# A change to a kernel

A Trainium2 kernel in Tile for eight cores. Each change is traced through the code before it is run; then its result is given, and at the end why.

## The inputs

From the reference program:

~~~python
D_MODEL = 1024
BATCH = 1
SEQ = 512
DEPTH = 1
D_MIX = D_MODEL
D_ATTN = D_MIX // 2
D_POOL = D_MIX - D_ATTN
HEAD_DIM = 64
ATTN_HEADS = D_ATTN // HEAD_DIM
DILATED_PATTERNS = ((128, 1), (512, 4), (2048, 16))
WBLK = 128
POOL_WINDOWS = (2, 4, 8, 16)
N_POOL_GROUPS = len(POOL_WINDOWS)
POOL_GROUP_DIM = D_POOL // N_POOL_GROUPS
PEER_HEADS = 8
N_KEYS = 128
N_EXPERTS = N_KEYS * N_KEYS
PEER_TOPK = 16
PEER_QDIM = 256
PEER_HALF = PEER_QDIM // 2
TOKEN_CHUNK = 128
EPS = 1e-6
NEG = -1e30
kernel_name = "hymba_dilated_pool_peer_block"
_drawn_inputs = setup_float32
def setup_float32(seed: int = 0) -> dict:
    key = jax.random.key(0)
    ks = jax.random.split(key, 13)
    f32 = jnp.float32
    x = jax.random.normal(ks[0], (BATCH, SEQ, D_MODEL), f32)
    norm_mix = 1.0 + 0.1 * jax.random.normal(ks[1], (DEPTH, D_MODEL), f32)
    w_in = jax.random.normal(ks[2], (DEPTH, D_MODEL, 3 * D_ATTN + D_POOL), f32) * D_MODEL ** -0.5
    w_pool = jax.random.normal(ks[3], (DEPTH, N_POOL_GROUPS, POOL_GROUP_DIM, POOL_GROUP_DIM), f32) * POOL_GROUP_DIM ** -0.5
    pool_scale = 1.0 + 0.1 * jax.random.normal(ks[4], (DEPTH, D_POOL), f32)
    w_out = jax.random.normal(ks[5], (DEPTH, D_MIX, D_MODEL), f32) * D_MIX ** -0.5
    norm_ffn = 1.0 + 0.1 * jax.random.normal(ks[6], (DEPTH, D_MODEL), f32)
    w_query = jax.random.normal(ks[7], (DEPTH, D_MODEL, PEER_HEADS * PEER_QDIM), f32) * D_MODEL ** -0.5
    sub_keys = jax.random.normal(ks[8], (DEPTH, PEER_HEADS, 2, N_KEYS, PEER_HALF), f32) * PEER_HALF ** -0.5
    expert_u = jax.random.normal(ks[9], (DEPTH, N_EXPERTS, D_MODEL), f32) * D_MODEL ** -0.5
    expert_v = jax.random.normal(ks[10], (DEPTH, N_EXPERTS, D_MODEL), f32) * PEER_TOPK ** -0.5
    norm_final = 1.0 + 0.1 * jax.random.normal(ks[11], (D_MODEL,), f32)
    return {"x": x, "norm_mix": norm_mix, "w_in": w_in, "w_pool": w_pool, "pool_scale": pool_scale,
            "w_out": w_out, "norm_ffn": norm_ffn, "w_query": w_query, "sub_keys": sub_keys,
            "expert_u": expert_u, "expert_v": expert_v, "norm_final": norm_final}
def setup_float32(seed=0):
    import zlib
    import numpy as np
    out = dict(_drawn_inputs(seed))
    spreads = {}
    factors = {}
    for name, (base, spread) in spreads.items():
        noise = np.random.default_rng([zlib.crc32(name.encode()), seed]).standard_normal(out[name].shape)
        drawn = base * np.exp(spread * noise) if base else spread * noise
        out[name] = __import__('jax').numpy.asarray(drawn.astype(out[name].dtype))
    for name, factor in factors.items():
        out[name] = (out[name] * factor).astype(out[name].dtype)
    return out
def setup_inputs():
    return {k: jnp.asarray(v).astype(jnp.bfloat16) for k, v in setup_float32(0).items()}
~~~

## The kernel

This version passes the check below.

~~~python
import numpy as np
import ml_dtypes
from concourse import mybir, bass
BF = mybir.dt.bfloat16
F32 = mybir.dt.float32
I32 = mybir.dt.int32
ALU = mybir.AluOpType
ACTF = mybir.ActivationFunctionType
RSQRT = ACTF.Abs_reciprocal_sqrt
AX = mybir.AxisListType
ALL = ("core_a", "core_b", "hbm")
NEG = -1e30
EPS = 1e-6
bf = ml_dtypes.bfloat16
def input_shard_spec():
    return {
        "expert_u": (None, ALL, None),
        "expert_v": (None, ALL, None),
        "w_query": (None, None, ALL),
        "sub_keys": (None, ALL, None, None, None),
    }
def _consts():
    q = np.arange(128)[:, None]
    k = np.arange(128)[None, :]
    def lnc(off):
        d = q - k + 128 * off
        c = ((d >= 0) & (d <= 128)).astype(int) + ((d >= 0) & (d % 4 == 0)) + ((d >= 0) & (d % 16 == 0))
        m = np.where(c > 0, np.log(np.maximum(c, 1)), NEG).astype(np.float32)
        hi = m.astype(bf)
        lo = np.where(c > 0, m - hi.astype(np.float32), 0.0).astype(bf)
        return hi, lo
    m0, m1, m2 = lnc(0), lnc(1), lnc(2)
    mask = np.concatenate([np.concatenate([m2[x], m1[x], m0[x]], 1) for x in range(2)], 1)
    p = np.arange(128)
    sel = (p[:, None] % 16 == np.arange(16)[None, :]).astype(np.float32)
    pat = np.concatenate([(p[:, None] // 8) == (p[None, :] // 8), (p[:, None] // 4) == (p[None, 0:64] // 4)], 1) / 1024.0
    code = np.broadcast_to(np.array([a * 16 + b for a, b in _cand()], np.float32), (128, 50))
    cb = np.concatenate([sel.astype(bf), pat.astype(bf), code.astype(bf)], 1)
    bands = np.zeros((8, 128, 288), np.float32)
    inv = np.zeros((8, 64, 129), np.float32)
    for c in range(8):
        w = (2, 4, 8, 16)[c // 2]
        s = np.arange(128)[:, None]
        t = np.arange(128)[None, :]
        band = ((t - s >= 0) & (t - s < w)).astype(np.float32)
        eye = np.eye(128)
        bands[c, :, 0:128] = band - eye * np.minimum(t + 1, w)
        bands[c, :, 128:256] = band - eye * w
        bands[c, :, 256:272] = (t + 128 - s < w)[:, 0:16]
        bands[c, :, 272:288] = p[:, None] == 16 * c + np.arange(16)[None, :]
        inv[c, :, 0:128] = 1.0 / np.minimum(np.arange(128) + 1, w)
        inv[c, :, 128] = 1.0 / w
    return mask.astype(bf), cb, bands.astype(bf), inv
def _cand():
    out = [(0, b) for b in range(16)]
    out += [(a, 0) for a in range(1, 16)]
    out += [(1, b) for b in range(1, 8)]
    out += [(2, b) for b in range(1, 5)]
    out += [(3, b) for b in range(1, 4)]
    out += [(4, b) for b in range(1, 3)]
    out += [(a, 1) for a in range(5, 8)]
    return out
def kernel(tc, ins, outs):
    nc = tc.nc
    V, S, P, T = nc.vector, nc.scalar, nc.gpsimd, nc.tensor
    G8 = [list(range(8))]
    mask_n, cb_n, bands_n, inv_n = _consts()
    mask_d = nc.inline_tensor(mask_n, name="c_mask")
    cb_d = nc.inline_tensor(cb_n, name="c_bf")
    bands_d = nc.inline_tensor(bands_n, name="c_band")
    inv_d = nc.inline_tensor(inv_n, name="c_inv")
    SYNC = mybir.DependencyInfo(mybir.DependencyClass.Sync, mybir.DependencyReason.DATA)
    stream = []
    def paced(depth, **kw):
        d = nc.sync.dma_start(**kw)
        if len(stream) >= depth:
            tc.add_manual_dep(d.ins, stream[-depth].ins.name, SYNC, reason="pace the weight stream")
        stream.append(d)
        return d
    ET = mybir.EngineType
    with tc.sbuf_pool(name="sb", bufs=1) as sb, tc.psum_pool(name="ps", bufs=1) as ps, \
            tc.manual_schedule(engines={ET.PE, ET.Activation, ET.DVE, ET.Pool, ET.SP}):
        def bank(dt, n, name, tag="b", bufs=5):
            return ps.tile([128, n], dt, name=name, tag=tag, bufs=bufs)
        def after(d, instr):
            tc.add_manual_dep(d.ins, instr.ins.name, SYNC, reason="hold the weight stream")
        x = sb.tile([128, 4, 1024], BF, name="x", tag="t8", bufs=3)
        xv = ins["x"][0].rearrange("(a p) d -> p a d", p=128)
        ident_t = sb.tile([128, 128], BF, name="ident")
        ident = ident_t[:]
        vec = sb.tile([20, 128], BF, name="vec")
        nc.sync.dma_start(out=x[:, 0, :], in_=xv[:, 0, :])
        nc.sync.dma_start(out=x[:, 1, :], in_=xv[:, 1, :])
        nc.scalar.dma_start(out=vec[0:8], in_=ins["norm_mix"][0].rearrange("(a p) -> a p", p=128))
        nc.sync.dma_start(out=x[:, 2, :], in_=xv[:, 2, :])
        pid = nc.sync.partition_id()
        win = sb.tile([128, 8, 4, 64], BF, name="win", tag="s4")
        wv = ins["w_in"][0].rearrange("(a p) (k c) -> p a k c", p=128, k=4)
        for k in range(4):
            if k == 2:
                nc.sync.dma_start(out=x[:, 3, :], in_=xv[:, 3, :])
            nc.sync.dma_start(out=win[:, :, k, :], in_=wv[:, :, k, bass.ds(pid * 64, 64)])
        mask_t = sb.tile([128, 768], BF, name="mask")
        nc.sync.dma_start(out=mask_t[:], in_=mask_d[:, :])
        mask = mask_t[:]
        bands = sb.tile([128, 288], BF, name="bands", tag="bands", bufs=1)
        inv = sb.tile([128, 129], F32, name="inv", tag="inv", bufs=1)
        epst = sb.tile([128, 1], F32, name="epst")
        V.memset(epst[:], EPS)
        diagc = sb.tile([128, 128], I32, name="diagc")
        P.iota(diagc[:], pattern=[[1, 128]], base=0, channel_multiplier=-1)
        dummy = sb.tile([128, 1], F32, name="dummy")
        def preload(func):
            S.activation(out=dummy[:], in_=epst[:], func=func)
        preload(RSQRT)
        wrm = sb.tile([128, 512], BF, name="wrm")
        V.memset(wrm[:], 0.0)
        V.tensor_scalar(ident, diagc[:], 0, None, op0=ALU.is_equal)
        def stir(n):
            pw = bank(F32, 512, "pw")
            for _ in range(n):
                T.matmul(pw[:], wrm[:, 0:128], wrm[:], start=True, stop=True)
        stir(5)
        onesf_t = sb.tile([128, 128], F32, name="onesf")
        V.memset(onesf_t[:], 1.0)
        onesf = onesf_t[:]
        onesb_t = sb.tile([128, 128], BF, name="onesb")
        V.memset(onesb_t[:], 1.0)
        onesb = onesb_t[:]
        qsc = sb.tile([128, 1], F32, name="qsc")
        V.memset(qsc[0:64], 0.125)
        V.memset(qsc[64:128], 1.0)
        kz = sb.tile([128, 512], BF, name="kz", tag="kz", bufs=1)
        V.memset(kz[64:128], 0.0)
        wpool = sb.tile([128, 4, 2, 128], BF, name="wpool", tag="wpool", bufs=1)
        smalls = [(vec[8:16], ins["norm_ffn"][0].rearrange("(a p) -> a p", p=128)),
                  (vec[16:20], ins["pool_scale"][0].rearrange("(a p) -> a p", p=128)),
                  (bands[:], bands_d[bass.ds(pid, 1), :, :].rearrange("o p f -> (o p) f")),
                  (inv[64:128], inv_d[bass.ds(pid, 1), :, :].rearrange("o p f -> (o p) f"))]
        big = []
        wo = []
        for c in range(2):
            w = sb.tile([128, 4, 1024], BF, name="w4", tag="w4", bufs=4)
            for g in range(2):
                r = c * 512 + g * 256
                big.append((w[:, 2 * g:2 * g + 2], ins["w_out"][0, r:r + 256].rearrange("(h p) d -> p h d", p=128)))
            wo += [w[:, r, :] for r in range(4)]
        woa, wop = wo[0:4], wo[4:8]
        big.insert(2, (wpool[64:128], ins["w_pool"][0].rearrange("g (h p) d -> p g h d", h=2)))
        dg = sb.tile([128, 4, 128], F32, name="dg", tag="un", bufs=3)
        u0 = sb.tile([128, 2, 1024], BF, name="un", tag="un", bufs=3)
        big.insert(3, (u0[:], ins["expert_u"][0].rearrange("(a p) c -> p a c", p=128)[:, 0:2, :]))
        for n, (o, i) in enumerate(big):
            paced(3, out=o, in_=i)
            for o, i in smalls[2 * n:2 * n + 2]:
                nc.sync.dma_start(out=o, in_=i)
        vecT = sb.tile([128, 20], BF, name="vecT")
        gmix, gffn, pscale = vecT[:, 0:8], vecT[:, 8:16], vecT[:, 16:20]
        ss = sb.tile([128, 4], F32, name="ss")
        rstd = sb.tile([128, 4], F32, name="rstd")
        xT = sb.tile([128, 8, 512], BF, name="xT", tag="t8", bufs=3)
        winb = sb.tile([128, 8, 256], BF, name="winb", tag="g4", bufs=4)
        def fold(E, k):
            E.tensor_tensor(winb[:, :, k * 64:(k + 1) * 64], win[:, :, k, :],
                            gexp[:], op=ALU.mult)
        def root(a0, a1):
            S.activation(out=rstd[:, a0:a1], in_=ss[:, a0:a1], func=RSQRT, scale=1.0 / 1024, bias=epst[:])
        prb = [bank(F32, 256, "prb") for _ in range(2)]
        def diag(a):
            S.mul(dg[:, a, :], ident, rstd[:, a:a + 1])
        def rowscale(a):
            T.matmul(prb[a // 2][:, a % 2 * 128:a % 2 * 128 + 128], onesf, dg[:, a, :], start=True, stop=True)
        def square(a):
            sq = sb.tile([128, 1024], BF, name="sq", tag="s2", bufs=4)
            S.activation(out=sq[:], in_=x[:, a, :], func=ACTF.Square, accum_out=ss[:, a:a + 1])
        pvec = ps.tile([128, 20], BF, name="pvec", tag="f", bufs=1)
        T.transpose(pvec[:, 0:8], vec[0:8], ident[0:8, 0:8])
        V.tensor_copy(gmix, pvec[:, 0:8])
        gexp = sb.tile([128, 8, 64], BF, name="gexp", tag="s2", bufs=4)
        V.tensor_copy(gexp[:], gmix.unsqueeze(2).to_broadcast([128, 8, 64]))
        def tokens(a):
            pt = ps.tile([128, 8, 128], BF, name="pt", tag="t", bufs=2)
            for k in range(8):
                T.transpose(pt[:, k, :], x[:, a, k * 128:(k + 1) * 128], ident)
            V.tensor_copy(xT[:, :, a * 128:(a + 1) * 128], pt[:])
        for a in range(3):
            tokens(a)
            square(a)
            if a == 1:
                fold(V, 0)
                root(0, 2)
                diag(0)
                diag(1)
        fold(V, 1)
        rowscale(0)
        rowscale(1)
        square(3)
        root(2, 4)
        diag(2)
        tokens(3)
        V.tensor_scalar(dg[:, 3, :], ident, rstd[:, 3:4], None, op0=ALU.mult)
        fold(V, 2)
        fold(V, 3)
        P.memset(wpool[0:64], 0.0)
        pqk = bank(F32, 512, "pqk")
        def qk(c, k0, k1):
            for k in range(k0, k1):
                T.matmul(pqk[:, c], winb[:, k, 0:128], xT[:, k, c], start=(k == 0), stop=(k == 7))
        rb = sb.tile([128, 512], F32, name="rb", tag="s2", bufs=4)
        c3, c4 = slice(0, 384), slice(384, 512)
        qk(c3, 0, 8)
        qk(c4, 0, 3)
        S.copy(rb[:, 0:256], prb[0][:])
        rowscale(2)
        rowscale(3)
        S.copy(rb[:, 256:512], prb[1][:])
        qk(c4, 3, 8)
        qT = sb.tile([128, 512], BF, name="qT", tag="qT", bufs=1)
        preload(ACTF.Exp)
        for c in (slice(0, 256), slice(256, 512)):
            V.scalar_tensor_tensor(kz[0:64, c], pqk[64:128, c], 1.0, rb[64:128, c], op0=ALU.mult, op1=ALU.mult)
        for c in (slice(384, 512), slice(0, 384)):
            V.scalar_tensor_tensor(qT[:, c], pqk[:, c], qsc[:], rb[:, c], op0=ALU.mult, op1=ALU.mult)
        ORD = (3, 2, 1, 0)
        psc, mx, den, pe, pn, ptp, pT = [[None] * 4 for _ in range(7)]
        prob = sb.tile([128, 8, 512], BF, name="prob", tag="t8", bufs=3)
        def masks(a):
            n = (a + 1) * 128
            psc[a] = bank(F32, 512, "psc")
            m = min(n, 384)
            for x in range(2):
                T.matmul(psc[a][:, n - m:n], ident, mask[:, x * 384 + 384 - m:x * 384 + 384], start=(x == 0), stop=False)
                if a == 3:
                    T.matmul(psc[a][:, 0:128], ident, mask[:, x * 384:x * 384 + 128], start=False, stop=False)
        def score(a):
            n = (a + 1) * 128
            T.matmul(psc[a][:, 0:n], qT[:, a * 128:(a + 1) * 128], kz[:, 0:n], start=False, stop=True)
        def peak(a):
            n = (a + 1) * 128
            mx[a] = sb.tile([128, 1], F32, name="mx", bufs=4)
            V.tensor_reduce(mx[a][:], psc[a][:, 0:n], axis=AX.X, op=ALU.max, negate=True)
        def expo(a):
            n = (a + 1) * 128
            pe[a] = prob[:, a]
            den[a] = sb.tile([128, 1], F32, name="den", bufs=4)
            S.activation(out=pe[a][:, 0:n], in_=psc[a][:, 0:n], func=ACTF.Exp, bias=mx[a][:], accum_out=den[a][:])
        msend = sb.tile([128, 8, 4, 16], BF, name="msend")
        po = [None] * 4
        sends = []
        def norm(a):
            n = (a + 1) * 128
            pn[a] = prob[:, 4 + a]
            V.reciprocal(den[a][:], den[a][:])
            d = V.tensor_scalar(pn[a][:, 0:n], pe[a][:, 0:n], den[a][:], None, op0=ALU.mult)
            return d
        def spread(a):
            ptp[a] = ps.tile([128, 4, 128], BF, name="ptp", tag="t", bufs=2)
            for b in range(a + 1):
                T.transpose(ptp[a][:, b, :], pn[a][:, b * 128:(b + 1) * 128], ident)
        def flip(a):
            pT[a] = prob[:, a].rearrange("p (b q) -> p b q", b=4)
            V.tensor_copy(pT[a][:, 0:a + 1, :], ptp[a][:, 0:a + 1, :])
        def windows(pwin, a0, a1):
            if a0 == 0:
                T.matmul(pwin[:, 0, :], vz[:, 0, :], bands[:, 0:128], start=True, stop=True)
            for a in range(max(a0, 1), a1):
                T.matmul(pwin[:, a, :], vz[:, a, :], bands[:, 128:256], start=True, stop=False)
                T.matmul(pwin[:, a, 0:16], vz[:, a - 1, :], bands[:, 256:272], start=False, stop=True)
        def window123(pwin):
            S.mul(msend[64:128, :, 1:4, :].rearrange("p s a j -> p a s j"),
                  pwin[64:128, 1:4, :].rearrange("p a (s j) -> p a s j", j=16), inv[64:128, 128:129])
        def window0(pwin):
            sends.append(V.tensor_tensor(msend[64:128, :, 0, :], pwin[64:128, 0, :].rearrange("p (s j) -> p s j", j=16),
                                         inv[64:128, 0:128].rearrange("p (s j) -> p s j", j=16), op=ALU.mult))
        def attend(a):
            if a % 2:
                po[a] = bank(F32, 256, "po")
            p_ = po[a | 1][:, a % 2 * 128:a % 2 * 128 + 128]
            for b in range(a + 1):
                T.matmul(p_, vz[:, b, :], pT[a][:, b, :], start=(b == 0), stop=(b == a))
            if a % 2 == 0:
                sends.append(S.copy(msend[0:64, :, a:a + 2, :].rearrange("p s a j -> p a s j"),
                                    po[a | 1][0:64, :].rearrange("p (a s j) -> p a s j", a=2, j=16)))
        vz = sb.tile([128, 4, 128], BF, name="vz")
        pvz = [ps.tile([128, 2, 128], F32, name="pvz", tag="f", bufs=1), None]
        def values(a):
            for k in range(8):
                T.matmul(pvz[a // 2][:, a % 2, :], xT[:, k, a * 128:(a + 1) * 128], winb[:, k, 128:256],
                         start=(k == 0), stop=(k == 7))
        def scale_values(a):
            S.mul(vz[:, a, :], pvz[a // 2][:, a % 2, :], rstd[:, a:a + 1])
        masks(3)
        masks(2)
        masks(1)
        pvz[1] = ps.tile([128, 2, 128], F32, name="pvz2", tag="b", bufs=5)
        score(3)
        peak(3)
        expo(3)
        masks(0)
        score(2)
        peak(2)
        expo(2)
        score(1)
        peak(1)
        expo(1)
        score(0)
        values(0)
        values(1)
        scale_values(0)
        scale_values(1)
        values(2)
        norm(3)
        peak(0)
        expo(0)
        norm(2)
        spread(3)
        values(3)
        scale_values(2)
        scale_values(3)
        flip(3)
        spread(2)
        norm(1)
        flip(2)
        norm(0)
        pwin = ps.tile([128, 4, 128], F32, name="pwin", tag="f", bufs=1)
        windows(pwin, 0, 2)
        spread(1)
        windows(pwin, 2, 4)
        window123(pwin)
        flip(1)
        spread(0)
        attend(3)
        flip(0)
        attend(2)
        attend(1)
        window0(pwin)
        attend(0)
        uv = ins["expert_u"][0].rearrange("(a p) c -> p a c", p=128)
        vv = ins["expert_v"][0].rearrange("(a p) c -> p a c", p=128)
        un = []
        def load_u(g, dep=None, depth=2):
            u = sb.tile([128, 2, 1024], BF, name="un", tag="un", bufs=3)
            d = paced(depth, out=u[:], in_=uv[:, 2 * g:2 * g + 2, :])
            if dep is not None:
                after(d, dep)
            un.append(u)
        un.append(u0)
        u1 = sb.tile([128, 2, 1024], BF, name="un", tag="un", bufs=3)
        un.append(u1)
        paced(3, out=u1[:, 0, 0:512], in_=uv[:, 2, 0:512])
        after(paced(3, out=u1[:, 0, 512:1024], in_=uv[:, 2, 512:1024]), sends[-1])
        paced(5, out=u1[:, 1], in_=uv[:, 3, :])
        keys = sb.tile([128, 2, 128], BF, name="keys")
        wq = sb.tile([128, 8, 256], BF, name="wq")
        paced(4, out=wq[:], in_=ins["w_query"][0].rearrange("(a p) c -> p a c", p=128))
        u34 = sb.tile([128, 4, 1024], BF, name="u34", tag="t8", bufs=3)
        ud = []
        def load_ud(g, u=None, dep=None, depth=2):
            if u is None:
                u = sb.tile([128, 2, 1024], BF, name="ud", tag="un", bufs=3)[:]
            for q in range(4):
                kw = dict(out=u[32 * q:32 * q + 32].rearrange("p a (e c) -> p (a e) c", e=4),
                          in_=ins["expert_u"][0][g * 256:(g + 1) * 256, q * 256:(q + 1) * 256].rearrange("(a p) c -> p a c", p=32))
                if q == 0:
                    d = paced(depth, **kw)
                    if dep is not None:
                        after(d, dep)
                else:
                    d = nc.sync.dma_start(**kw)
                    if q == 3:
                        stream[-1] = d
            ud.append(u)
            return d
        load_u(2, None, 3)
        identf = sb.tile([128, 128], F32, name="identf")
        P.tensor_copy(identf[:], ident)
        mrecv = sb.tile([128, 8, 64], BF, name="mrecv")
        pieces = ((0, 2, 1), (2, 4, 15), (4, 8, 18))
        halls = [sb.tile([128, 8, b - a, 64], BF, name=f"hall{a}") for a, b, _ in pieces]
        def hall(k, n=1):
            i = min(k // 2, 2)
            return halls[i][:, :, k - 2 * i:k - 2 * i + n, :]
        lrecv = sb.tile([128, 192], BF, name="lrecv")
        gx = [sb.tile([128, 8, 16, 16], BF, name=f"gx{t}") for t in range(4)]
        yrecv = [sb.tile([128, 8, 128], BF, name=f"yr{t}") for t in range(3)]
        ylast = [sb.tile([128, 768 if h == 0 else 256], BF, name=f"yl{h}") for h in range(2)]
        frecv = [sb.tile([128, 8, 128], BF, name=f"fr{t}") for t in range(3)]
        fr3 = sb.tile([64, 8, 256], BF, name="fr3")
        frecv += [fr3[0:32], fr3[32:64]]
        shared = [mrecv[:], lrecv[:]] + [h[:] for h in halls] + [g[:] for g in gx] + [y[:] for y in yrecv + ylast] + [f[:] for f in frecv]
        with tc.collective(replica_groups=G8, shared_outs=shared, sems=19) as cc:
            cc.remote_dma_broadcast_einops(mrecv[:], msend[:].rearrange("p s t j -> p s (t j)"),
                                           remote_sem=cc.sems[0], rearrange="R p S f -> S p R f")
            cc.wait_inc(cc.sems[0], 16, acquire=[mrecv[:]])
            iotab = sb.tile([128, 128, 16], BF, name="iotab")
            P.iota(iotab[:], pattern=[[1, 128], [0, 16]], base=0, channel_multiplier=0, allow_small_or_imprecise_dtypes=True)
            iota16 = sb.tile([128, 16, 16], BF, name="iota16")
            P.iota(iota16[:], pattern=[[1, 16], [0, 16]], base=0, channel_multiplier=0, allow_small_or_imprecise_dtypes=True)
            uT = sb.tile([128, 16, 8, 128], BF, name="uT")
            def flop_u(e, tag="t"):
                pu = ps.tile([128, 8, 128], BF, name="pu", tag=tag, bufs=2 if tag == "t" else 5)
                for k in range(8):
                    T.transpose(pu[:, k, :], un[e // 2][:, e % 2, k * 128:(k + 1) * 128], ident)
                return pu
            def keep_u(e, pu, E):
                (V.tensor_copy if E is V else S.copy)(uT[:, e], pu[:])
            def prep_u(e, E, tag="t"):
                keep_u(e, flop_u(e, tag), E)
            pv2 = ps.tile([128, 20], BF, name="pv2", tag="t", bufs=2)
            T.transpose(pv2[:], vec[:], ident[0:20, 0:20])
            V.tensor_copy(vecT[:, 8:20], pv2[:, 8:20])
            pxo = ps.tile([128, 8, 64], F32, name="pxo", tag="t", bufs=2)
            for k in range(8):
                for a in range(4):
                    T.matmul(pxo[:, k, a * 16:(a + 1) * 16], x[:, a, k * 128:(k + 1) * 128], bands[:, 272:288], start=True, stop=True)
            xoT = sb.tile([128, 8, 64], BF, name="xoT")
            V.tensor_copy(xoT[:], pxo[:])
            groups = ((0, 4), (4, 7), (7, 8))
            preload(RSQRT)
            px2s = [bank(F32, 64 * (k1 - k0), "px2") for k0, k1 in groups]
            prep_u(0, S)
            pmx = bank(F32, 256, "pmx")
            for g in range(4):
                for h in range(2):
                    T.matmul(pmx[:, g * 64:(g + 1) * 64], wpool[:, g, h, :], mrecv[:, 2 * g + h, :],
                             start=(h == 0), stop=(h == 1))
            mpair = sb.tile([128, 4, 64], BF, name="mpair")
            mr = mrecv[0:64].rearrange("p (g h) t -> p g h t", h=2)
            for h in range(2):
                V.tensor_copy(mpair[64 * h:64 * h + 64], mr[:, :, h, :])
            mixT = sb.tile([128, 4, 64], BF, name="mixT")
            V.tensor_tensor(mixT[:], pmx[:].rearrange("p (g t) -> p g t", g=4),
                            pscale.unsqueeze(2).to_broadcast([128, 4, 64]), op=ALU.mult)
            x2T = sb.tile([128, 8, 64], F32, name="x2T")
            sqT = sb.tile([128, 8, 64], BF, name="sqT")
            x2g = sb.tile([128, 8, 64], F32, name="x2g", tag="s2", bufs=4)
            def px2(k):
                g = 0 if k < 4 else 1 if k < 7 else 2
                return px2s[g][:, (k - groups[g][0]) * 64:(k - groups[g][0] + 1) * 64]
            def proj_a(k):
                for r in range(4):
                    T.matmul(px2(k), woa[r][:, k * 128:(k + 1) * 128], mpair[:, r, :], start=(r == 0 and k < 4), stop=False)
            def proj_p(k):
                for g in range(4):
                    T.matmul(px2(k), wop[g][:, k * 128:(k + 1) * 128], mixT[:, g, :], start=False,
                             stop=(g == 3 and k not in (4, 5)))
            def sums(g):
                ks = slice(*groups[g])
                v = px2s[g][:].rearrange("p (k t) -> p k t", t=64)
                if g == 0:
                    V.tensor_tensor(x2T[:, ks], v, xoT[:, ks], op=ALU.add)
                    v = x2T[:, ks]
                S.activation(out=sqT[:, ks], in_=v, func=ACTF.Square)
                V.tensor_tensor(x2g[:, ks], v, gffn[:, ks].unsqueeze(2).to_broadcast([128, groups[g][1] - groups[g][0], 64]), op=ALU.mult)
            def keep_sums(g):
                V.tensor_copy(x2T[:, slice(*groups[g])], px2s[g][:].rearrange("p (k t) -> p k t", t=64))
            proj_a(0)
            for g in (1, 2):
                T.matmul(px2s[g][:], ident, xoT[:, groups[g][0]:groups[g][1], :], start=True, stop=False)
            for k in (4, 5, 6, 7):
                proj_a(k)
            proj_p(0)
            proj_p(4)
            for k in (1, 2, 3):
                proj_a(k)
                proj_p(k)
            for k in (5, 6, 7):
                proj_p(k)
            sums(0)
            sums(1)
            sums(2)
            pu1 = flop_u(1)
            pss = bank(F32, 64, "pss")
            for k in range(8):
                T.matmul(pss[:], onesb, sqT[:, k, :], start=(k == 0), stop=(k == 7))
            r2 = sb.tile([128, 64], F32, name="r2")
            S.activation(out=r2[:], in_=pss[:], func=RSQRT, scale=1.0 / 1024, bias=epst[:])
            hfT = sb.tile([128, 8, 64], BF, name="hfT", tag="qT", bufs=1)
            for (k0, k1, sem), hp in zip(pieces, halls):
                h_done = V.tensor_tensor(hfT[:, k0:k1], x2g[:, k0:k1], r2[:].unsqueeze(1).to_broadcast([128, k1 - k0, 64]), op=ALU.mult)
                cc.remote_dma_broadcast_einops(hp[:].rearrange("p r k t -> p r (k t)"),
                                               hfT[:, k0:k1].rearrange("p k t -> p (k t)"),
                                               remote_sem=cc.sems[sem], repeat="R p f -> S p R f")
                cc.wait_inc(cc.sems[sem], 16, acquire=[hp[:]])
            keep_u(1, pu1, V)
            prep_u(2, S)
            prep_u(3, V, "b")
            def flip_u(e):
                V.transpose(out=uT[:, e].rearrange("p k (a c) -> p a k c", a=4),
                            in_=ud[e // 2 - 3][:, e % 2].rearrange("p (a k c) -> p a k c", a=4, k=8))
            sc = sb.tile([128, 4, 2, 128], I32, name="sc", tag="s4")
            keep_sums(1)
            keep_sums(2)
            prep_u(4, S, "b")
            prep_u(5, V)
            preload(ACTF.Gelu)
            load_ud(3, u34[:, 0:2, :], h_done, 3)
            load_ud(4, u34[:, 2:4, :], None, 3)
            paced(2, out=keys[:], in_=ins["sub_keys"][0, 0].rearrange("p k c -> k p c"))
            load_ud(5, depth=4)
            cb = sb.tile([128, 258], BF, name="cb")
            paced(3, out=cb[:], in_=cb_d[:, :])
            keyc_t = sb.tile([128, 128], I32, name="keyc")
            P.iota(keyc_t[:], pattern=[[1, 128]], base=0, channel_multiplier=0)
            keyc = keyc_t[:]
            code_t = sb.tile([128, 50], I32, name="code")
            P.tensor_copy(code_t[:], cb[:, 208:258])
            code = code_t[:]
            pat_t = sb.tile([128, 192], F32, name="pat")
            P.tensor_copy(pat_t[:], cb[:, 16:208])
            pat = [pat_t[:, 0:128], pat_t[0:64, 128:192]]
            sel_t = sb.tile([128, 4, 16, 4], BF, name="sel")
            P.memset(sel_t[:], 0.0)
            for kk in range(4):
                P.tensor_copy(sel_t[:, kk, :, kk], cb[:, 0:16])
            sel = sel_t[:].rearrange("p a j k -> p a (j k)")
            qr = sb.tile([128, 2, 4, 128], BF, name="qr", tag="s2", bufs=4)
            pqs = [bank(F32, 512, "pq") for _ in range(2)]
            for k0, k1, _ in pieces:
                for p_ in range(2):
                    for k in range(k0, k1):
                        T.matmul(pqs[p_][:], wq[:, k, p_ * 128:(p_ + 1) * 128], hall(k)[:, :, 0, :], start=(k == 0), stop=(k == 7))
            for p_ in range(2):
                pq = pqs[p_]
                qr_done = S.copy(qr[:, p_].rearrange("p t (r j) -> p r t j", r=8),
                       pq[:].rearrange("p (r t j) -> p r t j", r=8, t=4))
            hallp = sb.tile([128, 4, 8, 2, 64], BF, name="hallp", tag="t8", bufs=3)
            for g in range(4):
                for q in range(4):
                    d = (nc.sync if q % 2 else nc.gpsimd).dma_start(
                        out=hallp[32 * g:32 * g + 32, q].rearrange("p r h t -> p r (h t)"),
                        in_=hall(2 * g, 2)[32 * q:32 * q + 32].rearrange("p r h t -> p r (h t)"))
                    if g == q == 0:
                        after(d, qr_done)
            for g in range(6, 8):
                load_ud(g)
            vt = []
            for g in range(8):
                if g % 2 == 0:
                    w = sb.tile([128, 4, 1024], BF, name="w4", tag="w4", bufs=4)
                h = g % 2 * 2
                paced(2, out=w[:, h:h + 2], in_=vv[:, 2 * g:2 * g + 2, :])
                vt += [w[:, h, :], w[:, h + 1, :]]
            gfin4 = sb.tile([64, 256], BF, name="gfin4")
            paced(2, out=gfin4[:], in_=ins["norm_final"].rearrange("(k c) -> k c", k=4).unsqueeze(0).to_broadcast([16, 4, 256]))
            gfin = sb.tile([128, 128], BF, name="gfin")
            paced(2, out=gfin[:], in_=ins["norm_final"].rearrange("(k c) -> k c", k=8).unsqueeze(0).to_broadcast([16, 8, 128]))
            act = [sb.tile([128, 8, 4, 128], BF, name="act", tag="t8", bufs=3) for _ in range(2)]
            def hidden(e):
                pa = bank(F32, 512, "pa")
                for k in range(8):
                    T.matmul(pa[:], uT[:, e, k, :], hall(k)[:, :, 0, :] if e < 6 else hallp[:, k % 4, :, k // 4, :], start=(k == 0), stop=(k == 7))
                S.activation(out=act[e // 8][:, e % 8].rearrange("p t (r j) -> p r t j", r=8),
                             in_=pa[:].rearrange("p (r t j) -> p r t j", r=8, t=4), func=ACTF.Gelu)
            for e in range(6, 12):
                flip_u(e)
            hidden(0)
            pk = ps.tile([128, 2, 128], BF, name="pk", tag="f", bufs=1)
            for p_ in range(2):
                T.transpose(pk[:, p_, :], keys[:, p_, :], ident)
            keysT = sb.tile([128, 2, 128], BF, name="keysT")
            S.copy(keysT[:], pk[:])
            hidden(1)
            for t2 in range(2):
                psr = bank(F32, 512, "psr")
                for t in range(2):
                    for p_ in range(2):
                        c = (t * 2 + p_) * 128
                        T.matmul(psr[:, c:c + 128], qr[:, p_, t2 * 2 + t, :], keysT[:, p_, :], start=True, stop=True)
                V.scalar_tensor_tensor(sc[:, t2 * 2:t2 * 2 + 2].rearrange("p t h k -> p (t h) k"),
                                       psr[:].bitcast(I32).rearrange("p (c k) -> p c k", k=128), -128,
                                       keyc.unsqueeze(1).to_broadcast([128, 4, 128]),
                                       op0=ALU.bitwise_and, op1=ALU.bitwise_or)
            top = sb.tile([128, 4, 2, 16], F32, name="top", tag="inv", bufs=1)
            scf = sc[:].bitcast(F32)
            def top16(views):
                for o, v in views:
                    V.max(out=o[:, 0:8], in_=v)
                for o, v in views:
                    V.match_replace(out=v, in_to_replace=o[:, 0:8], in_values=v, imm_value=-3.0e38)
                for o, v in views:
                    V.max(out=o[:, 8:16], in_=v)
            for t in range(4):
                top16([(top[:, t, p_], scf[:, t, p_, :]) for p_ in range(2)])
                if t >= 2:
                    flip_u(10 + t)
            idx = sb.tile([128, 4, 2, 16], I32, name="idx")
            V.tensor_scalar(idx[:], top[:].bitcast(I32), 127, None, op0=ALU.bitwise_and)
            idxe = sb.tile([128, 4, 2, 16, 16], BF, name="idxe", tag="g4", bufs=4)
            for p_ in range(2):
                P.tensor_copy(idxe[:, :, p_], idx[:, :, p_, :].unsqueeze(3).to_broadcast([128, 4, 16, 16]))
            cand = sb.tile([128, 4, 50], F32, name="cand")
            def seg(o, n, a0, a1, b0, b1):
                ta = top[:, :, 0, a0:a1]
                tb = top[:, :, 1, b0:b1]
                if a1 - a0 == 1:
                    ta = ta.to_broadcast([128, 4, n])
                if b1 - b0 == 1:
                    tb = tb.to_broadcast([128, 4, n])
                V.tensor_tensor(cand[:, :, o:o + n], ta, tb, op=ALU.add)
            seg(0, 16, 0, 1, 0, 16)
            seg(16, 15, 1, 16, 0, 1)
            seg(31, 7, 1, 2, 1, 8)
            seg(38, 4, 2, 3, 1, 5)
            seg(42, 3, 3, 4, 1, 4)
            seg(45, 2, 4, 5, 1, 3)
            seg(47, 3, 5, 8, 1, 2)
            cp = sb.tile([128, 4, 50], I32, name="cp")
            V.scalar_tensor_tensor(cp[:], cand[:].bitcast(I32), -256, code.unsqueeze(1).to_broadcast([128, 4, 50]),
                                   op0=ALU.bitwise_and, op1=ALU.bitwise_or)
            cpf = cp[:].bitcast(F32)
            best = sb.tile([128, 4, 16], F32, name="best")
            top16([(best[:, t], cpf[:, t, :]) for t in range(4)])
            gt = sb.tile([128, 4, 16], F32, name="gt")
            V.tensor_tensor(gt[:], best[:], best[:, :, 0:1].to_broadcast([128, 4, 16]), op=ALU.subtract)
            pos = sb.tile([128, 4, 2, 16], I32, name="pos")
            bi = best[:].bitcast(I32)
            V.tensor_scalar(pos[:, :, 0], bi, 255, 4, op0=ALU.bitwise_and, op1=ALU.logical_shift_right)
            V.tensor_scalar(pos[:, :, 1], bi, 15, None, op0=ALU.bitwise_and)
            posb = sb.tile([128, 8, 16], BF, name="posb")
            V.tensor_copy(posb[:], pos[:].rearrange("p t h k -> p (t h) k"))
            lst = sb.tile([128, 3, 4, 16], BF, name="lst")
            idxv = idxe[:].rearrange("p t h a k -> p (t h) a k")
            eqs = sb.tile([128, 8, 16, 16], BF, name="eq", tag="g4", bufs=4)
            def gather(E, t0, t1):
                n = 2 * (t1 - t0)
                c = slice(2 * t0, 2 * t1)
                eq = eqs[:, c]
                V.tensor_tensor(eq, posb[:, c].unsqueeze(2).to_broadcast([128, n, 16, 16]),
                                iota16[:].unsqueeze(1).to_broadcast([128, n, 16, 16]), op=ALU.is_equal)
                E.tensor_tensor(eq, eq, idxv[:, c], op=ALU.mult)
                for w in (8, 4, 2):
                    E.tensor_tensor(eq[:, :, 0:w], eq[:, :, 0:w], eq[:, :, w:2 * w], op=ALU.add)
                e4 = eq.rearrange("p (t h) a k -> p t h a k", h=2)
                E.tensor_tensor(lst[:, 0:2, t0:t1].rearrange("p h t k -> p t h k"), e4[:, :, :, 0], e4[:, :, :, 1], op=ALU.add)
            gather(P, 3, 4)
            gather(V, 0, 3)
            gs = sb.tile([128, 4], F32, name="gs")
            for e in range(2, 5):
                hidden(e)
            S.activation(out=gt[:], in_=gt[:], func=ACTF.Exp)
            V.tensor_reduce(gs[:], gt[:], axis=AX.X, op=ALU.add)
            V.reciprocal(gs[:], gs[:])
            V.tensor_tensor(lst[:, 2], gt[:], gs[:].unsqueeze(2).to_broadcast([128, 4, 16]), op=ALU.mult)
            for e in range(5, 11):
                hidden(e)
            lsend = sb.tile([16, 8, 4, 3, 16], BF, name="lsend", tag="s4")
            for t2 in range(2):
                pl = ps.tile([128, 8, 128], BF, name="pl", tag="t", bufs=2)
                for t in range(2):
                    for f in range(3):
                        T.transpose(pl[0:16, t * 3 + f, :], lst[:, f, t2 * 2 + t, :], ident)
                for t in range(2):
                    V.tensor_copy(lsend[:, :, t2 * 2 + t].rearrange("k s f j -> k f s j"),
                                  pl[0:16, t * 3:t * 3 + 3, :].rearrange("k f (s j) -> k f s j", s=8))
            flip_u(14)
            flip_u(15)
            cc.remote_dma_broadcast_einops(lrecv[:], lsend[:].rearrange("k s t f j -> k s (t f j)"),
                                           remote_sem=cc.sems[2], rearrange="R k S f -> S (R k) f")
            cc.wait_inc(cc.sems[2], 16, acquire=[lrecv[:]])
            lf = lrecv[:].rearrange("p (t f j) -> p t f j", t=4, f=3)
            oij = []
            def onehots(t, j0=0, j1=16):
                if j0 == 0:
                    oi = sb.tile([128, 128, 16], BF, name="oi", tag="g4", bufs=4)
                    oj = sb.tile([128, 128, 16], BF, name="oj", tag="g4", bufs=4)
                    oij.append((oi, oj))
                oi, oj = oij[t]
                js = slice(j0, j1)
                bc = lambda f: lf[:, t, f, js].unsqueeze(1).to_broadcast([128, 128, j1 - j0])
                V.tensor_tensor(oj[:, :, js], iotab[:, :, js], bc(1), op=ALU.is_equal)
                V.tensor_tensor(oi[:, :, js], iotab[:, :, js], bc(0), op=ALU.is_equal)
                V.tensor_tensor(oj[:, :, js], oj[:, :, js], bc(2), op=ALU.mult)
            gsends = {}
            def dense(t, j4s):
                oi, oj = oij[t]
                if j4s[0] == 0:
                    gsends[t] = sb.tile([128, 8, 16, 16], BF, name="gsend", tag="un", bufs=3)
                gsend = gsends[t]
                for j4 in j4s:
                    pg = ps.tile([128, 4, 128], F32, name="pg", tag="t", bufs=2)
                    for j1 in range(4):
                        j = j4 * 4 + j1
                        T.matmul(pg[:, j1, :], oj[:, :, j], oi[:, :, j], start=True, stop=True)
                    S.copy(gsend[:, :, :, j4 * 4:j4 * 4 + 4].rearrange("p s i j -> p j s i"),
                           pg[:].rearrange("p j (s i) -> p j s i", s=8))
                if j4s[-1] == 3:
                    cc.remote_dma_broadcast_einops(gx[t][:].rearrange("p r i j -> p r (i j)"),
                                                   gsend[:].rearrange("p s i j -> p s (i j)"),
                                                   remote_sem=cc.sems[3 + t], rearrange="R p S f -> S p R f")
                    cc.wait_inc(cc.sems[3 + t], 16, acquire=[gx[t][:]])
            def gate(t, h):
                av = act[h][:, :, t, :].rearrange("p e (r j) -> p e r j", r=8)
                V.tensor_tensor(av, av, gx[t][:, :, h * 8:h * 8 + 8, :].rearrange("p r e j -> p e r j"), op=ALU.mult)
            onehots(0, 0, 8)
            onehots(0, 8, 16)
            onehots(1)
            onehots(2)
            x2b = sb.tile([128, 512], F32, name="x2b", tag="s2", bufs=4)
            V.transpose(out=x2b[:], in_=x2T[:].rearrange("p k t -> p (k t)"))
            x2d = nc.dram_tensor("x2_rows", [4, 32, 8, 2, 32], F32)
            d_out = paced(2, out=x2d.rearrange("q r k h s -> (q r) (k h s)"), in_=x2b[:])
            x2r = sb.tile([128, 3, 128], F32, name="x2r", tag="wpool", bufs=1)
            x2l = sb.tile([64, 2, 128], F32, name="x2l", tag="kz", bufs=1)
            def rows(t):
                return x2d[:, t % 2 * 16:t % 2 * 16 + 16, :, t // 2, :]
            for t in range(3):
                d = paced(2, out=x2r[:, t, :].rearrange("p (q s) -> p q s", q=4), in_=rows(t).rearrange("q j k s -> (j k) q s"))
                tc.add_manual_dep(d.ins, d_out.ins.name, SYNC, reason="rows written")
            for m in range(2):
                d = paced(2, out=x2l[:, m, :].rearrange("p (q s) -> p q s", q=4),
                          in_=rows(3).rearrange("q j (k m) s -> m (j k) q s", m=2)[m])
                tc.add_manual_dep(d.ins, d_out.ins.name, SYNC, reason="rows written")
            hidden(11)
            hidden(12)
            dense(0, (0, 1))
            hidden(13)
            dense(0, (2, 3))
            hidden(14)
            dense(1, (0, 1))
            gate(0, 0)
            hidden(15)
            dense(1, (2, 3))
            gate(0, 1)
            onehots(3)
            py = [None] * 4
            def value(t, es, hs=(0, 1)):
                if es[0] == 0:
                    if hs[0] == 0:
                        py[t] = [None, None]
                    for h in hs:
                        py[t][h] = bank(F32, 512, "py")
                for e in es:
                    for h in hs:
                        T.matmul(py[t][h][:], act[e // 8][:, e % 8, t, :], vt[e][:, h * 512:(h + 1) * 512],
                                 start=(e == 0), stop=(e == 15))
            def reduce_out(t):
                ysend = sb.tile([128, 8, 128], BF, name="ysend", tag="s2", bufs=4)
                yf = ysend[:].rearrange("p k c -> p (k c)")
                S.copy(yf[:, 0:512], py[t][0][:])
                V.tensor_copy(yf[:, 512:1024], py[t][1][:])
                cc.remote_dma_broadcast_einops(yrecv[t][:], ysend[:], remote_sem=cc.sems[7 + t],
                                               rearrange="R (S p) k f -> S (p k) R f")
                cc.wait_inc(cc.sems[7 + t], 16, acquire=[yrecv[t][:]])
            def send_half(h, ysend):
                sem = cc.sems[10 if h == 0 else 16]
                cc.remote_dma_broadcast_einops(ylast[h][:], ysend[:], remote_sem=sem, rearrange="R (S p) f -> S (R p) f")
                cc.wait_inc(sem, 16, acquire=[ylast[h][:]])
            fin = {}
            def squares(t, y, n, c):
                fs = sb.tile([128, 1], F32, name="fs", bufs=2)
                fsq = sb.tile([128, 256], BF, name="fsq", tag="bands", bufs=1)
                S.activation(out=fsq[0:n, 0:c], in_=y, func=ACTF.Square, accum_out=fs[0:n])
                fin[t] = y, fs
            def total(t):
                acc = sb.tile([128, 128], F32, name="acc", bufs=2)
                V.tensor_reduce(acc[:], yrecv[t][:].rearrange("p r f -> p f r"), axis=AX.X, op=ALU.add)
                V.tensor_tensor(acc[:], acc[:], x2r[:, t, :], op=ALU.add)
                squares(t, acc[:], 128, 128)
            def total_last(part):
                if part == 0:
                    fin[3] = ps.tile([64, 256], F32, name="px3", tag="f", bufs=1)
                    T.matmul(fin[3][:], identf[0:64, 0:64], x2l[:].rearrange("p m c -> p (m c)"), start=True, stop=False)
                for kk in ((0, 1, 2), (3,))[part]:
                    T.matmul(fin[3][:], sel[:, kk, :], ylast[part][:, kk % 3 * 256:kk % 3 * 256 + 256],
                             start=False, stop=(kk == 3))
                if part == 1:
                    squares(3, fin[3][:], 64, 256)
            def finish(t):
                y, fs = fin[t]
                n, c, k = (64, 256, 4) if t == 3 else (128, 128, 8)
                if t == 3:
                    yg = sb.tile([64, 256], F32, name="yg", tag="qT", bufs=1)
                    V.tensor_tensor(yg[:], y, gfin4[:], op=ALU.mult)
                pfs = bank(F32, 1, "pfs")
                T.matmul(pfs[0:n], pat[t // 3], fs[0:n], start=True, stop=True)
                fr = sb.tile([128, 1], F32, name="frs", bufs=2)
                S.activation(out=fr[0:n], in_=pfs[0:n], func=RSQRT, bias=epst[0:n])
                fo = sb.tile([128, 256], BF, name="fo", bufs=2)
                ov = outs[0][0, t * 128:(t + 1) * 128].rearrange("(r j) (k c) -> (j k) r c", r=8, k=k)
                if t < 3:
                    V.scalar_tensor_tensor(fo[:, 0:c], y, fr[:], gfin[:], op0=ALU.mult, op1=ALU.mult)
                else:
                    S.mul(fo[0:32], yg[0:32], fr[0:32])
                    V.tensor_scalar(fo[32:64], yg[32:64], fr[32:64], None, op0=ALU.mult)
                for p0, p1, sem in (((0, n, 11 + t),) if t < 3 else ((0, 32, 14), (32, 64, 17))):
                    cc.remote_dma_broadcast_einops(frecv[t + p0 // 32][:], fo[p0:p1, 0:c], remote_sem=cc.sems[sem],
                                                   repeat="R p f -> S p R f")
                    cc.wait_inc(cc.sems[sem], 16, acquire=[frecv[t + p0 // 32][:]])
                    nc.sync.dma_start(out=ov[p0:p1], in_=frecv[t + p0 // 32][:])
            preload(RSQRT)
            value(0, range(0, 8))
            dense(2, (0, 1))
            gate(1, 0)
            gate(1, 1)
            value(0, range(8, 16))
            dense(2, (2, 3))
            reduce_out(0)
            for c in range(2):
                value(1, range(c * 4, c * 4 + 4))
                dense(3, (c * 2,))
                dense(3, (c * 2 + 1,))
            gate(2, 0)
            gate(2, 1)
            total(0)
            value(1, range(8, 12))
            finish(0)
            value(1, range(12, 16))
            reduce_out(1)
            gate(3, 0)
            gate(3, 1)
            value(2, range(0, 10))
            total(1)
            value(2, range(10, 14))
            finish(1)
            value(2, range(14, 16))
            reduce_out(2)
            value(3, range(0, 12), (0,))
            total(2)
            value(3, range(12, 16), (0,))
            pq4 = [bank(F32, n, "pq4") for n in (256, 128, 128)]
            def value_last(parts):
                for e in range(16):
                    for h in parts:
                        c0, n = ((512, 256), (768, 128), (896, 128))[h]
                        T.matmul(pq4[h][:], act[e // 8][:, e % 8, 3, :], vt[e][:, c0:c0 + n], start=(e == 0), stop=(e == 15))
            yh0 = sb.tile([128, 768], BF, name="yh0", tag="s2", bufs=4)
            V.tensor_copy(yh0[:, 0:512], py[3][0][:])
            value_last((0,))
            finish(2)
            S.copy(yh0[:, 512:768], pq4[0][:])
            send_half(0, yh0)
            value_last((1, 2))
            yh1 = sb.tile([128, 256], BF, name="yh1", tag="s2", bufs=4)
            S.copy(yh1[:, 0:128], pq4[1][:])
            V.tensor_copy(yh1[:, 128:256], pq4[2][:])
            send_half(1, yh1)
            total_last(0)
            total_last(1)
            finish(3)
~~~

## The check

Each version is built for the chip and then run in the instruction-level simulator with its race detector on. The run must end, and the outputs must be finite and agree with the reference within bounds. A version can fail by a data race, a semaphore race, a deadlock, NaN or inf, wrong values, a read of memory that it has not written, or a refusal by the build. The simulator fills memory that was never written with NaN and refuses most reads of bytes that still belong to an earlier tile. Tile gives a tile its slot at its first write; tiles of one tag take their slots in the order in which the code first writes them, while other ready work may be reordered; a deadlock over slots is found when the kernel is built. The race detector takes semaphore waits and drains, with what follows from them, as order. Queue order serves between TensorE's matmuls and transposes, except in the row-tile case below; on another engine it does not order a compute instruction's write after an earlier compute instruction's read, whatever the distance. It also counts as data races, when nothing orders them, two engines on one PSUM bank and 32-partition quadrant, reads included; two matmuls from different row tiles of one tiling mode into one bank and quadrant; and two Pool instructions in which different Q7 cores both read or both write the same 16 partitions, the cores being counted from each operand's start partition. A wait on an engine's compute instruction covers its earlier compute instructions. Most reads of SBUF or PSUM bytes last written under another tensor's name are refused, padding included.

## Change 1, to the kernel above

~~~diff
--- before.py
+++ after.py
@@ -355,23 +355,25 @@
         paced(4, out=wq[:], in_=ins["w_query"][0].rearrange("(a p) c -> p a c", p=128))
         u34 = sb.tile([128, 4, 1024], BF, name="u34", tag="t8", bufs=3)
         ud = []
-        def load_ud(g, u=None, dep=None, depth=2):
+        def load_ud(g, u=None, dep=None, depth=2, qs=(0, 1, 2, 3)):
             if u is None:
                 u = sb.tile([128, 2, 1024], BF, name="ud", tag="un", bufs=3)[:]
-            for q in range(4):
+            for q in qs:
                 kw = dict(out=u[32 * q:32 * q + 32].rearrange("p a (e c) -> p (a e) c", e=4),
                           in_=ins["expert_u"][0][g * 256:(g + 1) * 256, q * 256:(q + 1) * 256].rearrange("(a p) c -> p a c", p=32))
-                if q == 0:
+                if q == qs[0]:
                     d = paced(depth, **kw)
                     if dep is not None:
                         after(d, dep)
                 else:
                     d = nc.sync.dma_start(**kw)
-                    if q == 3:
+                    if q == qs[-1]:
                         stream[-1] = d
-            ud.append(u)
+            if qs[-1] == 3:
+                ud.append(u)
             return d
         load_u(2, None, 3)
+        load_ud(3, u34[:, 0:2, :], None, 3, (0, 1))
         identf = sb.tile([128, 128], F32, name="identf")
         P.tensor_copy(identf[:], ident)
         mrecv = sb.tile([128, 8, 64], BF, name="mrecv")
@@ -494,7 +496,7 @@
             prep_u(4, S, "b")
             prep_u(5, V)
             preload(ACTF.Gelu)
-            load_ud(3, u34[:, 0:2, :], h_done, 3)
+            load_ud(3, u34[:, 0:2, :], h_done, 3, (2, 3))
             load_ud(4, u34[:, 2:4, :], None, 3)
             paced(2, out=keys[:], in_=ins["sub_keys"][0, 0].rearrange("p k c -> k p c"))
             load_ud(5, depth=4)
@@ -695,34 +697,19 @@
             onehots(0, 0, 8)
             onehots(0, 8, 16)
             onehots(1)
-            onehots(2)
-            x2b = sb.tile([128, 512], F32, name="x2b", tag="s2", bufs=4)
-            V.transpose(out=x2b[:], in_=x2T[:].rearrange("p k t -> p (k t)"))
-            x2d = nc.dram_tensor("x2_rows", [4, 32, 8, 2, 32], F32)
-            d_out = paced(2, out=x2d.rearrange("q r k h s -> (q r) (k h s)"), in_=x2b[:])
-            x2r = sb.tile([128, 3, 128], F32, name="x2r", tag="wpool", bufs=1)
-            x2l = sb.tile([64, 2, 128], F32, name="x2l", tag="kz", bufs=1)
-            def rows(t):
-                return x2d[:, t % 2 * 16:t % 2 * 16 + 16, :, t // 2, :]
-            for t in range(3):
-                d = paced(2, out=x2r[:, t, :].rearrange("p (q s) -> p q s", q=4), in_=rows(t).rearrange("q j k s -> (j k) q s"))
-                tc.add_manual_dep(d.ins, d_out.ins.name, SYNC, reason="rows written")
-            for m in range(2):
-                d = paced(2, out=x2l[:, m, :].rearrange("p (q s) -> p q s", q=4),
-                          in_=rows(3).rearrange("q j (k m) s -> m (j k) q s", m=2)[m])
-                tc.add_manual_dep(d.ins, d_out.ins.name, SYNC, reason="rows written")
             hidden(11)
             hidden(12)
+            hidden(13)
             dense(0, (0, 1))
-            hidden(13)
             dense(0, (2, 3))
             hidden(14)
-            dense(1, (0, 1))
             gate(0, 0)
             hidden(15)
+            onehots(2, 0, 8)
+            gate(0, 1)
+            onehots(2, 8, 16)
+            dense(1, (0, 1))
             dense(1, (2, 3))
-            gate(0, 1)
-            onehots(3)
             py = [None] * 4
             def value(t, es, hs=(0, 1)):
                 if es[0] == 0:
@@ -793,6 +780,22 @@
             dense(2, (0, 1))
             gate(1, 0)
             gate(1, 1)
+            onehots(3)
+            x2b = sb.tile([128, 512], F32, name="x2b", tag="s2", bufs=4)
+            V.transpose(out=x2b[:], in_=x2T[:].rearrange("p k t -> p (k t)"))
+            x2d = nc.dram_tensor("x2_rows", [4, 32, 8, 2, 32], F32)
+            d_out = paced(2, out=x2d.rearrange("q r k h s -> (q r) (k h s)"), in_=x2b[:])
+            x2r = sb.tile([128, 3, 128], F32, name="x2r", tag="wpool", bufs=1)
+            x2l = sb.tile([64, 2, 128], F32, name="x2l", tag="kz", bufs=1)
+            def rows(t):
+                return x2d[:, t % 2 * 16:t % 2 * 16 + 16, :, t // 2, :]
+            for t in range(3):
+                d = paced(2, out=x2r[:, t, :].rearrange("p (q s) -> p q s", q=4), in_=rows(t).rearrange("q j k s -> (j k) q s"))
+                tc.add_manual_dep(d.ins, d_out.ins.name, SYNC, reason="rows written")
+            for m in range(2):
+                d = paced(2, out=x2l[:, m, :].rearrange("p (q s) -> p q s", q=4),
+                          in_=rows(3).rearrange("q j (k m) s -> m (j k) q s", m=2)[m])
+                tc.add_manual_dep(d.ins, d_out.ins.name, SYNC, reason="rows written")
             value(0, range(8, 16))
             dense(2, (2, 3))
             reduce_out(0)
~~~

### Trace

1. The hunks in order.
 - `load_ud` gains `qs`: the paced DMA is the first of `qs`, `stream[-1] = d` falls on the last, and `ud.append(u)` needs `qs[-1] == 3`.
 - A new call `load_ud(3, u34[:, 0:2, :], None, 3, (0, 1))` comes after `load_u(2, None, 3)`, so u34 (tag t8, 3 slots) is first written before the collective opens.
 - The old call for group 3 now has `(2, 3)`.
 - `onehots(2)` (tag g4, 4 slots) is split in two halves and moves after `gate(0, 0)`. `hidden(13)` moves ahead of `dense(0, (0, 1))`, and `dense(1)` moves after `hidden(15)`.
 - `onehots(3)` and the whole x2 block (x2b tag s2, x2r tag wpool, x2l tag kz, DRAM `x2_rows`) move after `gate(1, 1)`.

2. The `qs` loop by hand. First call, qs=(0,1): q=0 writes partitions 0 to 31 through `paced`, and dep is None. q=1 writes 32 to 63 on SP, and 1 == qs[-1] replaces stream[-1]. No append. Second call, qs=(2,3): q=2 writes 64 to 95, paced with `after(d, h_done)`, q=3 writes 96 to 127, stream[-1] is replaced and ud is appended. Groups 4 to 7 use the default, so ud is [3,4,5,6,7] and `ud[e // 2 - 3]` for e=6 gives 0 and for e=15 gives 4. All 128 partitions of `u34[:, 0:2]` are written before `flip_u(6)`. The source columns are `q * 256`, with q taken from `qs`, so each quarter keeps its own columns.

3. Pacing. At the new call the stream ends u1's third piece, wq, u2, so stream[-3] is an earlier DMA on the same queue. At the second call the tail is wq, u2, ud3a, and stream[-3] is wq. Every pacing edge points backward, so pacing alone cannot close a cycle. The second piece still waits on h_done, later than u2; nothing needs to come before it on SP except already issued loads.

4. The t8 slots. Order of first writes: x, xT, prob, u34, hallp, act, act. Does the early u34 write land on live bytes? x is still read by the `pxo` matmuls, `T.matmul(pxo[:, k, ...], x[:, a, ...], bands[:, 272:288])`, which are written after the new DMA. xT has its last reader in `values(3)`, and prob in `attend(0)`, both written earlier. If u34 takes xT's slot, the DMA waits for those PE matmuls, and all of them precede it.

5. If instead u34 gets x's slot, SP stops until pxo ends. What does pxo need? It needs x, bands (loaded early on SP) and the PSUM tag t, whose ptp tiles are drained by `flip`. On PE it follows `attend(0)` and the `pv2` transpose, which needs vec, also loaded early. None of these needs an SP DMA after ud3a, nor mrecv. So even that choice gives a wait that ends, provided that the opening of the collective does not itself wait for SP; the printed lines do not show how it opens. With xT's slot free the question does not arise.

6. Later t8 tiles. hallp and act[0] take the other two slots, freed by prob and x. act[1], first written by `hidden(8)`, needs a fourth: u34 is released after `flip_u(6)` to `flip_u(9)`, issued on DVE before `hidden(0)`. These flips need groups 3 and 4, and hence h_done, which precedes them on DVE. No cycle. The rotation is what it was, apart from which physical slot u34 has.

7. The g4 slots. Slots are held by oj0, oi0, oj1, oi1 after `onehots(1)`. `onehots(2, 0, 8)` has j0 == 0, so it creates a pair and appends oij[2]. It needs oi0 and oj0 released, by the `dense(0, ...)` matmuls. PE runs hidden(11), (12), (13), dense(0), (14), (15), dense(1). dense(0) needs only onehots(0). `onehots(2, 8, 16)` skips the allocation and uses oij[2], columns 8 to 15. `dense(2, (0, 1))` reads j 0 to 7 and `dense(2, (2, 3))` j 8 to 15; all 16 are written earlier on DVE, and PE waits for them through Tile.

8. Does DVE order now create a cycle? `gate(0, 0)` waits for gx[0] from all eight cores, ahead of `onehots(2)`. Each core's send follows dense(0) and the ACT copies into gsend, with no dependence on that gate or on anything after it in DVE. `gate(0, 1)` needs hidden(8) to hidden(15), which are PE and ACT work using banks that ACT drains. So every core reaches its send. `gate(0, 0)` touches act[0], while hidden(14) and hidden(15) write act[1], so these do not meet.

9. `onehots(3)` needs oi1 and oj1 released, by dense(1), now after hidden(15) on PE and needing only onehots(1). On DVE it comes after `gate(1, 1)`, which waits for gx[1], sent after dense(1). PE proceeds to `value(0, range(0, 8))`, `dense(2, (0, 1))`, `value(0, range(8, 16))`, all fed by earlier DVE work, and meets `dense(3, (0,))` after `reduce_out(0)`. The `V.tensor_copy(yf[:, 512:1024], py[0][1])` comes after onehots(3) on DVE and waits on PE work before dense(3). Closed.

10. gsend (tag un, 3 slots): order dense 0, 1, 2, 3 is unchanged, and so is the order of the sends on sems[3] to sems[6]. gsend3 needs gsend0's send finished, far earlier. Semaphores 3 and 4 each keep one send and one wait of 16.

11. The x2 block. Does a reader now precede it? `x2r` is first read in `total(0)`, after `reduce_out(0)`, and `x2l` in `total_last(0)`; both are below. The s2 order stays x2g, qr, x2b, ysend, since reduce_out(0) comes after the block. `x2T` is written by `sums(0)`, `keep_sums(1)` and `keep_sums(2)`, long before. wpool's last reader is pmx and kz's is `score(0)`, so both single slots are free. The DMA completion order is carried by `tc.add_manual_dep(d.ins, d_out.ins.name, SYNC, ...)`, which moves along for all five reads; the Trainium skill's DMA page says queue order would not serve, and here a completion wait does.

12. Names and PSUM. `rows`, `x2r` and `x2l` are bound before `total` and `total_last` run. pg stays in tag t with 2 banks, pa and py in tag b with 5; banks are whole and the drains are on ACT or DVE under Tile's waits. Apart from the two halves of `onehots(2)`, whose shapes `onehots(0, 0, 8)` and `onehots(0, 8, 16)` already use, operands have the shapes they had, so no new operand rule is touched.

13. Weighing. The riskiest new access is the early write of u34 while x still has pxo readers to come. It closes by the slot rule: xT, last read in `values(3)`, is already free, and pxo needs nothing later from SP in any case. The remaining doubt is how the unseen collective entry treats a pending slot. Everything else keeps its producers ahead of its consumers, so a pass is forecast.

Verdict before the run: it passes the check (chance of passing: 83 in 100).

### Result

The version passed the check.

## Why change 1 passed

A near version read memory that it had not written, or went out of bounds:

~~~text
concourse.bass_interp.WorkerFailure: Worker process crashed during simulation: 2 (exit code 1), 3 (exit code 1), 4 (exit code 1), 5 (exit code 1), 6 (exit code 1)
Worker 2 raised RuntimeError: Attempt to read data for sbuf tensor act_736 (id: 102) accessed memory that's potentially conflicting with
- u34_393 (line 356, id: 52)
(The other workers' errors are in this exception's `raised`, and on stderr.)
~~~

From that version to this one:

~~~diff
--- before.py
+++ after.py
@@ -705,9 +705,10 @@
             hidden(14)
             gate(0, 0)
+            hidden(15)
+            onehots(2, 0, 8)
             gate(0, 1)
-            hidden(15)
+            onehots(2, 8, 16)
             dense(1, (0, 1))
             dense(1, (2, 3))
-            onehots(2)
             py = [None] * 4
             def value(t, es, hs=(0, 1)):
~~~

The easiest place to break was `gate(0, 1)`, which the change moves ahead of `dense(1, ...)`. With h = 1 it multiplies `act[1][:, :, 0, :]` in place over all eight `e` entries, the outputs of `hidden(8)` to `hidden(15)`. Here `hidden(15)`, which fills entry 7 (`act[e // 8][:, e % 8]`), is still written above the gate, with only `onehots(2, 0, 8)` between them, so Tile orders DVE's read after ACT's write.

The near version had `gate(0, 1)` before `hidden(15)`. Seven of the eight entries were then written and entry 7 was not. `act` and `u34` share `tag="t8", bufs=3`, both 8192 bytes per partition, so entry 7 still held `u34` data. The message names that pair: `act_736` conflicting with `u34_393`. `act_736` is the second `act` tile, since all of `act[0]` is written before any gate and nothing reads `act` before the gates. Two rules decide it: Tile orders a read only after writes that the code places earlier, and, as the check states, most reads of bytes belonging to an earlier tile are refused, DVE's read here among them. In the kernel before the change, `hidden(15)` also stood above `gate(0, 1)`.

On a chip the near order would likely multiply stale bytes and then let `hidden(15)` store an ungated entry (not run).

The trace in hindsight. Step 8 came closest: "`gate(0, 1)` needs hidden(8) to hidden(15)" is right, but it was used against a cycle, and no step checked that `hidden(15)` is written above the gate. Step 13 therefore named the early `u34` write as riskiest, missing the coverage of `act[1]`. Step 6's slot chain, with `act[1]` following `u34`, agrees with the message of the near version. Step 5 rested on the unseen opening of the collective; the pass settles that doubt for this version in the simulator, and step 13's as well.

To carry over. When an in-place operation over a whole tile is moved among the calls that fill that tile, list every slice it reads and check that each slice's writer still comes earlier in the code, above all where the tile reuses a slot.
